# A change to a kernel

A Trainium2 kernel in raw Bass. Each change is traced through the code before it is run; then its result is given, and at the end why.

## The inputs

From the reference program:

~~~python
D_MODEL = 1024
BATCH = 1
SEQ = 512
DEPTH = 1
GRID_W = 64
CTX_LEN = 256
NA_HEADS = 8
NA_HEAD_DIM = 64
NA_WIDTH = NA_HEADS * NA_HEAD_DIM
NA_KH = 8
NA_KW = 16
NA_QB_W = 16
NA_KB_W = NA_QB_W + NA_KW
NA_NCB = GRID_W // NA_QB_W
HG_HEADS = 4
HG_DK = 128
HG_WIDTH = HG_HEADS * HG_DK
HG_CHUNK = 64
MIX_WIDTH = NA_WIDTH + HG_WIDTH
IN_COLS = 3 * NA_WIDTH + 5 * HG_WIDTH
PEER_HEADS = 8
PEER_NKEYS = 128
PEER_EXPERTS = PEER_NKEYS * PEER_NKEYS
PEER_TOPK = 16
PEER_DQ = 256
PEER_BLOCK = 128
N_MOD = 6
EPS = 1e-6
DEPTH_2 = 2
BLOCK = 128
RET_HEADS = 4
RET_DIM = 128
SB_HEADS = 8
SB_DIM = 64
DIFF_HEADS = 8
DIFF_DIM = 64
REL_BUCKETS = 32
REL_MAX_DIST = 128
D_FF = 2816
CONV_W = 3
ALPHA = (2 * DEPTH_2) ** 0.25
BETA = (8 * DEPTH_2) ** -0.25
LN_EPS = 1e-5
ROPE_BASE = 10000.0
RET_W = RET_HEADS * RET_DIM
SB_W = SB_HEADS * SB_DIM
EVEN_IN = 4 * RET_W + 3 * SB_W
EVEN_SPLITS = [RET_W, 2 * RET_W, 3 * RET_W, 4 * RET_W, 4 * RET_W + SB_W, 4 * RET_W + 2 * SB_W]
def setup_inputs(seed=0):
    out = dict(first_inputs(seed))
    for name, value in second_inputs(seed + 1).items():
        if name != "x":
            out[name + "_2"] = value
    return out
def setup_inputs(seed=0):
    import zlib
    import numpy as np
    out = dict(_drawn_inputs(seed))
    spreads = {}
    factors = {'b_mod': 4.555,
     'norm1': 4.495,
     'norm2': 13.128,
     'na_rpb': 8.0,
     'hg_lb': 4.556,
     'hg_norm': 5.717,
     'lam_q1_2': 8.0,
     'lam_k1_2': 8.0,
     'lam_q2_2': 42.44,
     'lam_k2_2': 33.528,
     'subln_g_2': 27.516,
     'conv_b_2': 6.339}
    for name, (base, spread) in spreads.items():
        noise = np.random.default_rng([zlib.crc32(name.encode()), seed]).standard_normal(out[name].shape)
        drawn = base * np.exp(spread * noise) if base else spread * noise
        out[name] = jnp.asarray(drawn.astype(out[name].dtype))
    for name, factor in factors.items():
        out[name] = (out[name] * factor).astype(out[name].dtype)
    return out
~~~

## The kernel

This version passes the check below. Parts that the changes do not touch are left out, as marked.

~~~python
from contextlib import ExitStack
import concourse.bass as bass
import numpy as np
from concourse import mybir
F32 = mybir.dt.float32
F32R = mybir.dt.float32r
U32 = mybir.dt.uint32
U8 = mybir.dt.uint8
ALU = mybir.AluOpType
ACT = mybir.ActivationFunctionType
AX = mybir.AxisListType
P = 128
D = 1024
KT = D // P
S = 512
C = 256
# ... lines 17 to 38 left out
NROW = 8
PARTS = [(0, 16 * a, 16 * b) for a, b in ((0, 1), (1, 2), (2, 4), (4, 8))] + [(j, 0, SLOTS) for j in range(1, TT)]
EXP_AT = [0, 0, 18, 36, 94, 184, 312]
EARLY, EARLY_IN_WQ, EARLY_FROM = 24, 18, 6
# ... lines 43 to 73 left out
NORM_FROM = {name: KT * j for j, name in enumerate(("h1", "hc", "h2", "x2", "x3", "x4", "x5", "out"))}
# ... lines 75 to 82 left out
def build(nc, t):
    ctx = ExitStack()
    place = {}
    with ctx:
# ... lines 87 to 95 left out
        def sem(name):
            return ctx.enter_context(nc.semaphore(name))
        RING = sb("RING", [P, NSLOT, BLK * P])
        RHI = sb("RHI", [P, NSLOT, BLK * P], F32R)
        XL, XC = sb("XL", [P, KT, S]), sb("XC", [P, KT, C])
# ... lines 101 to 105 left out
        MOD = sb("MOD", [P, 48, 2])
# ... lines 107 to 111 left out
        RHI_F = over("RHI", F32)
        PS = ctx.enter_context(nc.psum_tensor("PS", [P, 8 * 512], F32))
        PEER_UV = nc.dram_tensor("peer_uv", (NKEYS * NKEYS, 2 * D), F32, kind="Internal").ap()
        def bank(b, a=0, n=512):
            return PS[:, b * 512 + a:b * 512 + a + n]
        def ar(a, n):
            return AR[:, a:a + n]
        def par(name):
            a, n = PCOL[name]
            return PAR[:, a:a + n]
        s_in = sem("inputs_landed")
        w_landed = [sem(f"chunk_landed{j}") for j in range(NSLOT)]
        chunk_used = sem("chunk_used")
        phase = sem("phase_done")
        dve_step, act_step, pool_step = sem("vector_step"), sem("scalar_step"), sem("gpsimd_step")
# ... lines 127 to 133 stand in the diff
        def passing(eng, n):
            eng.drain().then_inc(phase, 1)
        class Steps:
            def __init__(self, eng, s):
                self.eng, self.s, self.n = eng, s, 0
            def done(self, ins):
                ins.then_inc(self.s, 1)
                self.n += 1
            def wait(self):
                self.eng.wait_ge(self.s, self.n)
        def weights(pe, c):
            pe.wait_ge(w_landed[c % NSLOT], 16 * (c // NSLOT + 1))
        def part(ring, c, a, n):
            return ring[:, c % NSLOT, a:a + n]
        def three_passes(out, stationary, moving, pe, start, stop):
# ... lines 149 to 160 left out
        VW = ar(12288, 4096).rearrange("p (a b) -> p a b", a=4)
        VC = ar(16384, 1024).rearrange("p (a b) -> p a b", a=4)
# ... lines 163 to 178 left out
        def rotary(eng, steps, src, dst, tmp):
            x1, x2 = (src.rearrange("p (n x) s -> p x n s", x=2)[:, x] for x in range(2))
# ... lines 181 to 206 left out
        HALVES = [slice(0, 64), slice(64, P)]
        NEGMAX, ROWSUM, ROWINV = (SMALL[:, 32 * j:32 * j + 32] for j in range(3))
        B = HLF[:, 0:3072]
        QE, AT, QK = [ar(0, 2048), ar(2048, 2048)], [ar(4096, 2048), ar(6144, 2048)], ar(8192, 2048)
# ... lines 211 to 233 left out
        EARLY_ROWS = [ar(28672, 2 * D), ar(24576, 2 * D), HLF[:, 0:2 * D], HLF[:, 2 * D:4 * D]]
        NEARLY = len(EARLY_ROWS)
# ... lines 236 to 267 left out
        DBY_POOL = 7
        s_bt, s_hm, masks_ready = sem("bias_table_landed"), sem("level_masks_landed"), sem("level_masks_ready")
        s_keys, s_even, s_strip = sem("keys_landed"), sem("even_tables_landed"), sem("strips_landed")
        cs_ready, mod_ready = sem("silu_c_ready"), sem("modulation_ready")
        mod_rows, mod_turned = sem("modulation_rows"), sem("modulation_turned")
        par_in, cs_filled = sem("parameters_landed"), sem("silu_c_filled")
        ctx_sq, ctx_sum, ctx_root, ctx_scaled = sem("ctx_sq"), sem("ctx_sum"), sem("ctx_root"), sem("ctx_scaled")
        n1 = {"use": 0, **{k: sem(f"n1_{k}") for k in ("sq", "sum", "root", "scaled")}}
        rms_sems = {k: sem(f"rms_{k}") for k in ("res", "sq", "sum", "root", "scaled")}
        n2, nf = ({"use": j, **rms_sems} for j in range(2))
        ln_sems = {k: sem(f"ln_{k}") for k in ("res", "sq", "sum", "root", "scaled", "mean", "dev")}
        ln = [{"use": j, **ln_sems} for j in range(4)]
        def after(eng, s, key, n, per):
            eng.wait_ge(s[key], s["use"] * per + n)
        v_turned, eye_ready = sem("v_turned"), sem("eye_ready")
        proj = [sem(f"proj{j}_evacuated") for j in range(3)]
# ... lines 284 to 297 stand in the diff
        tile_added = sem("tile_added")
        strip_split = sem("strips_split")
        sb_turned = sem("stick_breaking_halves_turned")
        rt = {k: sem(f"rt_{k}") for k in ("s", "d", "av", "o", "sum", "dev", "sq", "var", "root")}
        sb_const = sem("sb_constants_ready")
        st = {k: sem(f"sb_{k}") for k in ("z", "l", "read", "sp", "w", "a", "o", "ev")}
        up_sems = {k: sem(f"up_{k}") for k in ("c", "half", "evac", "sg", "full", "high", "act", "down")}
        up = [{"use": l, **up_sems} for l in range(2)]
        df = {k: sem(f"df_{k}") for k in ("lam", "lams", "lame", "late", "s", "max", "exp", "w", "t", "wt", "av", "o",
                                          "squares", "root", "scaled", "scaled_last", "turned")}
        dv_evac = sem("dv_evacuated")
        def copy_rows(eng, i, done):
            rows, x = slice(COPY_ROWS * (i // 2), COPY_ROWS * (i // 2 + 1)), i % 2
            eng.dma_start(PEER_UV[rows, D * x:D * x + D], t[("peer_u", "peer_v")[x]][rows]).then_inc(done, 16)
# ... lines 312 to 320 stand in the diff
            return bank(4 - 2 * (tt % 2) + k // 4, P * (k % 4), P)
        nc_block = ctx.enter_context(nc.Block())
        @nc_block.sync
        def _(sp):
            sp.dma_start(PAR[:], t["par"]).then_inc(par_in, 16)
            sp.dma_start(XL[:], t["xl"]).then_inc(s_in, 16)
            sp.dma_start(XC[:], t["xc"]).then_inc(s_in, 16)
            sp.dma_start(IDN[:], t["ident"]).then_inc(s_in, 16)
            sp.dma_start(ONES[:], t["ones"]).then_inc(s_in, 16)
            for c in range(FIRST["rq"]):
                if c >= NSLOT:
                    sp.wait_ge(chunk_used, c - NSLOT + 1)
                sp.dma_start(RING[:, c % NSLOT, :], t["wstream"][c]).then_inc(w_landed[c % NSLOT], 16)
                for i in COPIES_AFTER.get(c, ()):
                    copy_rows(sp, i, uv_copied)
            with sp.Fori(FIRST["rq"] // NSLOT, NCHUNK // NSLOT) as g:
# ... lines 337 to 345 stand in the diff
            late = iter(range(COPIES - POOL_COPIES, COPIES))
            barrier(pool, 1)
            pool.dma_start(BT, t["na_bias"]).then_inc(s_bt, 16)
            barrier(pool, 2)
            pool.dma_start(XCF, t["level_masks"]).then_inc(s_hm, 16)
            pool.wait_ge(s_bt, 16)
            for i in range(2 * NA_STEPS):
                pair, b = divmod(i // 2, NCB)
                h = 2 * pair + i % 2
                off = QB * b - KC0[b]
                if i >= 4:
                    pool.wait_ge(na["s"], i - 3)
                if i % 2 == 0:
                    copy_rows(pool, next(late), uv_copied_late)
                if i % 8 == 3:
# ... lines 361 to 366 left out
            pool.memset(MROWS[2], 0.0).then_inc(phase, 1)
            pool.wait_ge(phase, 4 * 3)
            for d in range(2):
                s = hg[d]
                pool.memset(AT[d], 0.0).then_inc(s["at"], 1)
                after(pool, s, "ready", 1, 1)
                for y in range(14):
                    m, half = 1 << (y // 2), y % 2
                    if y >= 2:
                        after(pool, s, "qk", y - 1, 14)
                    bv = B[:, 1024 * half:1024 * half + 1024].rearrange("p (n m) -> p n m", m=2 * m)
                    ev = EW[:, 1024 * half:1024 * half + 1024].rearrange("p (n m) -> p n m", m=2 * m)
                    lo, hi = slice(0, m), slice(m, 2 * m)
# ... lines 380 to 386 left out
                for n, b in enumerate(HG_BLOCKS):
                    if n in (2, 4):
                        after(pool, s, "qk", 13 if n == 2 else 14, 14)
                    u = slice(4 * b, 4 * b + 4)
# ... lines 391 to 396 left out
            pool.dma_start(KEYS, t["keys"]).then_inc(s_keys, 16)
            pool.wait_ge(chunk_used, FIRST["out"] + KT)
            for i in late:
                copy_rows(pool, i, uv_copied_late)
            barrier(pool, 7)
            pool.wait_ge(uv_copied, 16 * (COPIES - POOL_COPIES))
            pool.wait_ge(uv_copied_late, 16 * POOL_COPIES)
            for i, (tt, lo, hi) in enumerate(PARTS):
                pool.wait_ge(pk_idx, i + 1)
                for j in range(lo, hi):
                    n = SLOTS * tt + j
                    if n == 2:
                        pool.wait_ge(ht_full, 2 * TT)
                    if n == EARLY:
                        pool.wait_ge(chunk_used, FIRST["wq"] + 16)
                        pool.wait_ge(pk_s, 16)
                    if NEARLY <= n < EARLY:
                        pool.wait_ge(scaled_used, n - NEARLY + 1)
                    if n >= EARLY + NROW:
                        pool.wait_ge(row_scaled, n - NROW + 1)
                    pool.indirect_dma_start(row(n), None, PEER_UV,
                                            bass.IndirectOffsetOnAxis(ap=IDX[:, n:n + 1], axis=0)
                                            ).then_inc(row_signal(n)[0], 16)
            barrier(pool, 8)
            for dst, name in ((COS, "cos"), (SIN, "sin"), (ar(19456, 2048), "decay"), (ar(21504, 512), "sb_masks")):
                pool.dma_start(dst, t[name]).then_inc(s_even, 16)
            barrier(pool, 9)
            pool.wait_ge(proj[1], 8)
            pool.wait_ge(s_even, 64)
            rotary(pool, steps, RK, RKR, HCF)
            barrier(pool, 10)
            for src, turned in ((SBQ, SBQ_TURNED), (SBK, SBK_TURNED)):
                for r, to in zip(HALVES, HALVES[::-1]):
                    pool.dma_start(turned[to], src[r]).then_inc(sb_turned, 16)
            for n in range(11, 15):
                barrier(pool, n)
            pool.dma_start(STRIP, t["strips"]).then_inc(s_strip, 16)
            barrier(pool, 15)
            for h in range(DBY_POOL):
                pool.wait_ge(df["root"], h + 1)
                for ib in range(TT):
# ... lines 438 to 445 stand in the diff
                pe.wait_ge(x_split, SPLIT_FROM[name] + k + 1)
            def parts(c, k):
                return part(RHI, c, P * k, P), part(RLO, c, P * k, P)
            def tile(xs, k, cols=slice(None)):
                return [x[:, k, cols] for x in xs]
            def tiles(c, n, xs, name, to, free, base=0, xs2=None, to2=None, follow=None, lead=None, lag=2):
                together = 3 if base == 0 else 0
                if together:
                    pe.wait_ge(w_split, nth_split(c + together - 1) + 1)
                for k in range(KT if together else 0):
                    if lead is not None:
                        lead(k)
                    split(name, k)
                    for i in range(together):
                        mm = three_passes(to(i), parts(c + i, k), tile(xs, k), pe, k == 0, k == KT - 1)
# ... lines 461 to 465 left out
                for i in range(together, n):
                    pe.wait_ge(w_split, nth_split(c + i) + 1)
                    b = base + i
                    if b >= 3:
                        if isinstance(free, dict):
                            after(pe, free, "res", b - 2, KT)
                        else:
                            pe.wait_ge(free, b - 2)
                    for k in range(KT):
                        mm = three_passes(to(b), parts(c + i, k), tile(xs, k), pe, k == 0, k == KT - 1)
# ... lines 476 to 485 left out
            def token_tiles(c, stationary, first, free, base):
                if free is not None:
                    pe.wait_ge(free, base)
                for j in range(4):
                    pe.wait_ge(w_split, nth_split(c + j) + 1)
                    for i, (xs, cols) in enumerate(stationary):
# ... lines 492 to 497 left out
            def token_columns(n):
                return slice(P * n, P * n + P)
            def total(b, src, ready, n=S, piece=None):
                for k in range(KT):
                    if piece is not None:
                        pe.wait_ge(ready, piece * (k + 1))
                    mm = pe.matmul(bank(b, 0, n), ONES[:], src[:, k, :], start=(k == 0), stop=(k == KT - 1))
                return mm
            squares = ar(0, 4096).rearrange("p (k s) -> p k s", k=KT)
            def add_up(b, x, k, s, ready, total):
                after(pe, s, ready, k + 1, KT)
# ... lines 509 to 513 left out
            def mean(s):
                return lambda k: add_up(6, XL, k, s, "res", "mean")
# ... lines 516 to 559 left out
            for i in range(10):
                pe.wait_ge(free, b - 2)
                src, n = (VW, i) if i < 8 else (VC, i - 8)
                for a in range(4):
                    mm = pe.transpose(bank(b % 3, P * a, P), src[:, a, token_columns(n)], IDN[:])
# ... lines 565 to 574 left out
            def na_scores(t):
# ... lines 576 to 579 left out
                for x, r in enumerate(HALVES):
                    pe.matmul(bank(2 * (t % 2) + x, 256, 256), QT[r, pair, P * b:P * b + P], KC[r, pair, :],
                              start=True, stop=True)
                for x, r in enumerate(HALVES):
# ... lines 584 to 596 left out
            def na_values(t):
# ... lines 598 to 601 left out
                for j, w in enumerate((2 * b, 2 * b + 1, 8, 9)):
                    for x, r in enumerate(HALVES):
# ... lines 604 to 610 left out
                    na_scores(t + 1)
                if t >= 2:
                    na_values(t - 2)
                if 1 <= t <= NA_STEPS:
                    na_turn(t - 1)
            barrier(pe, 3)
            made = iter(range(32))
            def modulate(n):
                for _ in range(n):
                    i = next(made)
                    modulation(FIRST["mod2"], [i], 6 + i // 16)
            for d in range(2):
                s = hg[d]
                modulate(6)
                after(pe, s, "ready", 1, 1)
# ... lines 626 to 632 stand in the diff
                        lhs, rhs = (Z[d], HQ) if x < 2 else (QK, QK)
                        mm = pe.matmul(PS[:, a:a + P], lhs[:, a:a + P], rhs[:, a:a + P], start=True, stop=True)
                    mm.then_inc(s["a"], 1)
                    if x % 2 == 1:
                        modulate(1)
# ... lines 638 to 644 stand in the diff
                    for j in range(4):
                        a = 512 * b + P * j
                        mm = pe.transpose(PS[:, a:a + P], EW[:, a:a + P], IDN[:])
                    mm.then_inc(s["kt"], 1)
                after(pe, s, "kz", 6, 6)
                for j in range(5):
                    for h in range(HG_HEADS):
                        u, n = unit(d, j, h)
                        mm = pe.matmul(bank(j, P * h, P), Z[d][:, u * P:u * P + P], IV[:, n, P * h:P * h + P],
                                       start=True, stop=True)
                    mm.then_inc(s["u"], 1)
                barrier(pe, 4 + d)
            for h in range(HG_HEADS):
                for n in range(TT):
                    u = (TT * h + n) * P
                    for d in range(2):
                        pe.matmul(bank(h, P * n, P), IV[:, n, P * h:P * h + P], AT[d][:, u:u + P], start=(d == 0),
# ... lines 662 to 677 left out
            def turn_tokens(i):
                tt, half = divmod(i, 2)
                if i >= 3:
                    pe.wait_ge(ht_evac, i - 2)
                for j in range(4):
                    mm = pe.transpose(bank(3 + i % 3, P * j, P), HL[:, 4 * half + j, P * tt:P * tt + P], IDN[:])
# ... lines 684 to 727 left out
            def rt_scores(t):
# ... lines 729 to 731 left out
                for x in range(2):
                    a = 2 * pair + x
                    for y, r in enumerate(HALVES):
# ... lines 735 to 762 left out
            def sb_scores(h):
# ... lines 764 to 772 left out
                def diagonal(j):
                    score(j, SBK_TURNED, SBQ_TURNED, other, b, P * j, slice(P * j, P * j + P), j == 0)
                score(1, SBK, SBQ, own, b + 2, 0, slice(256, S), True)
                diagonal(0)
                score(0, SBK, SBQ, own, b + 1, 0, slice(128, S), True)
# ... lines 778 to 780 left out
                score(2, SBK, SBQ, own, b + 2, 256, slice(384, S), False).then_inc(st["z"], 1)
            def sb_weights(h):
                pe.wait_ge(sb_const, 1)
                pe.wait_ge(st["sp"], h + 1)
# ... lines 785 to 802 left out
            def sb_values(p):
# ... lines 804 to 806 left out
                for n, (j, at, a, w) in enumerate(((0, 0, 0, 128), (0, 128, 512, 384), (1, 128, 128, 128),
                                                   (1, 256, 896, 256), (2, 256, 256, 128), (2, 384, 1152, 128),
                                                   (3, 384, 384, 128))):
                    for y, r in enumerate(HALVES):
# ... lines 811 to 830 left out
            def ffn(l):
# ... lines 832 to 845 left out
                after(pe, u, "act", 4 + FT, FT)
                c, follow = FIRST[f"down{l}"], mean(ln[2 * l + 1])
                for k in range(KT):
                    if k >= 3:
                        after(pe, ln[2 * l + 1], "res", k - 2, KT)
# ... lines 851 to 887 left out
            def df_scores(i):
# ... lines 889 to 894 left out
                q, k = slice(P * ib, P * ib + P), slice(0, n)
                to = [bank(2 * (i % 2) + x, 0, n) for x in range(2)]
                for x in range(2):
                    for m, y in enumerate(STRIPS):
                        pe.matmul(to[x], IDN_R[:], y[h // 4][:, h % 4, S - n:S], start=(m == 0), stop=False)
                for a, b, last in ((DQH[:, h], DKH[h], False), (DQH[:, h], DKL[:, h], False), (DQL[:, h], DKH[h], True)):
                    for x in range(2):
                        r = slice(64 * x, 64 * x + 64)
                        mm = pe.matmul(to[x], a[r, q], b[r, k], start=False, stop=last)
# ... lines 904 to 934 left out
                if h < DBY_POOL:
                    pe.wait_ge(df["scaled"], h + 1)
                else:
                    pe.wait_ge(df["scaled_last"], h - DBY_POOL + 1)
                if h >= 3:
                    split("mix3", h - 3)
                for ib in range(TT):
                    mm = pe.transpose(bank(3 + h % 3, P * ib, P), DO[:, h, P * ib:P * ib + P], IDN[:])
                mm.then_inc(df["turned"], 1)
            keep_clock(0, 6)
            for h in range(2):
                turn_head(h)
            keep_clock(0, 8)
            tiles(FIRST["out_o"], KT, MIX3S, "mix3", main, ln[2], follow=mean(ln[2]), lead=lambda k: turn_head(k + 2))
            variance(ln[2])
# ... lines 950 to 956 stand in the diff
            def chunk(c):
                act.wait_ge(chunk_used, c + 1)
            def root(out, src, scale, eps):
                steps.done(act.activation(out, src, ACT.Ln, scale=scale, bias=par(eps)))
                steps.wait()
                return act.activation(out, out, ACT.Exp, scale=-0.5)
            def rms(s, gain, shift, to):
                act.preload_act_table_set(LN_EXP)
                for k in range(KT):
                    after(act, s, "res", k + 1, KT)
                    act.activation(ar(S * k, S), XL[:, k, :], ACT.Square).then_inc(s["sq"], 1)
                after(act, s, "sum", 1, 1)
                root(STAT[:], bank(6), 1.0 / D, "eps").then_inc(s["root"], 1)
                scale(s, gain, shift, to)
            def scale(s, gain, shift, to):
                for k in range(KT):
                    after(act, s, "scaled", k + 1, KT)
                    act.activation(to[:, k, :], HL[:, k, :], ACT.Identity, scale=gain(k), bias=shift(k)).then_inc(norm_out, 1)
            def layer_norm(s, g, b):
                act.preload_act_table_set(LN_EXP)
                for k in range(KT):
                    after(act, s, "dev", k + 1, KT)
                    act.activation(ar(S * k, S), HL[:, k, :], ACT.Square).then_inc(s["sq"], 1)
                after(act, s, "sum", 1, 1)
                root(STAT[:], bank(7), 1.0 / D, "ln_eps").then_inc(s["root"], 1)
                scale(s, lambda k: g[:, k:k + 1], lambda k: b[:, k:k + 1], XL)
            def evacuate_rows(n, c, b):
                chunk(c + 15)
                act.activation(MROWS[n], bank(b), ACT.Copy).then_inc(mod_rows, 1)
# ... lines 986 to 988 left out
            act.activation(SQ[:, 0:4096], XL[:].rearrange("p k s -> p (k s)"), ACT.Square).then_inc(n1["sq"], 1)
# ... lines 990 to 998 left out
            for k in range(KT):
                act.wait_ge(ctx_scaled, k + 1)
                act.activation(HC[:, k, :], HC[:, k, :], ACT.Identity, scale=A1[:, k, 1:2],
                               bias=MOD[:, k, 1:2]).then_inc(norm_out, 1)
# ... lines 1003 to 1005 left out
            def done(ins):
                ins.then_inc(free, 1)
            for i in range(4):
                chunk(FIRST["q"] + i)
                done(act.activation(QT[:, i, :].rearrange("p (b r c) -> p r b c", b=NCB, r=ROWS),
                                    bank(b % 3).rearrange("p (r b c) -> p r b c", r=ROWS, b=NCB), ACT.Copy,
                                    scale=0.125))
                b += 1
            for i in range(4):
                chunk(FIRST["k"] + i)
                act.activation(KL[:, i, :], bank(b % 3), ACT.Copy)
                done(act.activation(KC[:, i, :], bank(3 + b % 3, 0, C), ACT.Copy))
                b += 1
            for i in range(4):
                chunk(FIRST["v"] + i)
                for w in range(NCB):
                    act.activation(VW[:, i, 2 * P * w:2 * P * w + 2 * P].rearrange("p (r j) -> p r j", r=ROWS),
                                   bank(b % 3).rearrange("p (r w) -> p r w", r=ROWS)[:, :, KC0[w]:KC0[w] + KB], ACT.Copy)
                done(act.activation(VC[:, i, :], bank(3 + b % 3, 0, C), ACT.Copy))
# ... lines 1025 to 1029 left out
            for i in range(10):
                act.wait_ge(v_turned, i + 1)
                done(act.activation(V[:, i, :], bank(b % 3), ACT.Copy))
# ... lines 1033 to 1035 left out
            for d, name in enumerate(("zf", "zb")):
# ... lines 1037 to 1042 left out
            for i in range(6):
                done(act.activation(IV[:, i, :], bank(i), ACT.Copy))
# ... lines 1045 to 1051 left out
            for t in range(NA_STEPS + 2):
                if t >= 2:
                    for x in range(2):
# ... lines 1055 to 1057 left out
                        act.activation(NPT[x], bank(4 + x), ACT.Copy).then_inc(na["pt"], 1)
                if t < NA_STEPS:
                    for x in range(2):
                        i = 2 * t + x
                        act.wait_ge(na["max"], i + 1)
                        if t >= 2:
                            act.wait_ge(na["t"], i - 3)
                        act.activation(NP_[i % 4], bank(2 * (t % 2) + x), ACT.Exp, bias=NEGMAX[:, i:i + 1],
                                       accum_out=ROWSUM[:, i:i + 1]).then_inc(na["exp"], 1)
            barrier(act, 3)
            for d in range(2):
                s = hg[d]
                if d == 0:
                    act.activation(EW, Z[0], ACT.Ln).then_inc(s["lf"], 1)
                after(act, s, "ready", 1, 1)
                act.activation(QE[d], B[:, 0:2048], ACT.Exp).then_inc(s["qe"], 1)
# ... lines 1074 to 1084 stand in the diff
                        act.activation(e, e, ACT.Exp).then_inc(s["e"], 1)
                    if n >= 2:
                        b = HG_BLOCKS[n - 2]
                        after(act, s, "kt", n - 1, 6)
                        act.activation(Z[d][:, 512 * b:512 * b + 512], bank(b), ACT.Copy).then_inc(s["kz"], 1)
                if d == 0:
                    act.activation(EW, Z[1], ACT.Ln).then_inc(s["lf"], 1)
                barrier(act, 4 + d)
            for h in range(HG_HEADS):
                act.wait_ge(ho["o"], h + 1)
                act.activation(HLF[:, 512 * h:512 * h + 512], bank(h), ACT.Copy)
                act.activation(HLF[:, 2048 + 512 * h:2560 + 512 * h], bank(h), ACT.Square).then_inc(ho["sq"], 1)
            for h in range(HG_HEADS):
                act.wait_ge(ho["sum"], h + 1)
                root(EW[:, 512 * h:512 * h + 512], bank((4, 5, 1, 0)[h]), 1.0 / P, "eps").then_inc(ho["root"], 1)
            evacuate_rows(1, FIRST["mod2"], 6)
# ... lines 1101 to 1108 left out
            def scores_out(q):
                for i in range(2 * q, 2 * q + 2) if q < TT else ():
                    tt, half = divmod(i, 2)
                    act.wait_ge(ht_full, i + 1)
                    act.activation(HT[:, tt, 512 * half:512 * half + 512], bank(3 + i % 3), ACT.Copy).then_inc(ht_evac, 1)
                act.wait_ge(pk_s, q + 1)
                act.activation(SCALL[:, :, q, :], bank(6 + q % 2).rearrange("p (t b) -> p t b", t=TT),
                               ACT.Copy).then_inc(pk_sc, 1)
            def scale_pair(n):
                for i, (tt, lo, hi) in enumerate(PARTS):
                    if n == SLOTS * tt + lo:
                        act.wait_ge(gate_ready, i + 1)
                act.wait_ge(dotted, n + 2)
                act.activation(GA[:, n:n + 2], RAW[:, n:n + 2], ACT.Gelu).then_inc(gelu, 1)
                act.wait_ge(gelu, n // 2 + 1)
                for x in range(2):
                    act.activation(WEIGHT[:, n + x:n + x + 1], GA[:, n + x:n + x + 1], ACT.Copy,
                                   scale=GATE[:, n + x:n + x + 1]).then_inc(weight_ready, 1)
                for x in range(2):
                    act.wait_ge(weight_ready, n + x + 1)
                    if EARLY <= n < EARLY + NSCALED:
                        act.wait_ge(scaled_used, EARLY if x or n > EARLY else EARLY - 1)
                    elif n >= EARLY:
                        act.wait_ge(scaled_used, n + x - NSCALED + 1)
                    act.activation(scaled_row(n + x), row(n + x)[:, D:2 * D], ACT.Copy,
                                   scale=WEIGHT[:, n + x:n + x + 1]).then_inc(row_scaled, 1)
            for i in range(16):
# ... lines 1136 to 1138 left out
                act.activation(Q2[:, i % 4, :], bank(i % 3), ACT.Copy).then_inc(wq_evac, 1)
# ... lines 1140 to 1152 left out
            rms(nf, lambda k: par("norm_f")[:, k:k + 1], lambda k: 0.0, XL)
# ... lines 1154 to 1156 left out
            for name, dst, func, by in (("rq", RQ, ACT.Copy, 1.0), ("rk", RK, ACT.Copy, 1.0), ("rg", RG, ACT.Silu, 1.0),
                                        ("sq", SBQ, ACT.Copy, 0.125), ("sk", SBK, ACT.Copy, 1.0)):
# ... lines 1159 to 1162 left out
            for name, dst, first in (("rv", RV, 4), ("sv", SV, 0)):
                chunk(FIRST[name] + 3)
                for i in range(TT):
                    act.activation(dst[:, i, :], bank(first + i), ACT.Copy).then_inc(free, 1)
            barrier(act, 10)
            act.preload_act_table_set(LN_EXP)
            for h in range(RET_HEADS):
                act.wait_ge(rt["av"], 2 * TT * (h // 2) + 2 * TT - 1 + h % 2)
                act.activation(RO[:, h, :], bank(3 + h % 2), ACT.Copy).then_inc(rt["o"], 1)
# ... lines 1172 to 1178 left out
            wide = lambda a: PS[:, a * 512:(a + 2) * 512].rearrange("p (n s) -> p n s", n=2)[:, :, 0:384]
# ... lines 1180 to 1230 left out
            for x in range(2):
                chunk(FIRST["dv"] + 4 * x + 3)
                for i in range(TT):
                    act.activation(DV[:, i, 512 * x:512 * x + 512], bank(4 - 4 * x + i), ACT.Copy).then_inc(dv_evac, 1)
# ... lines 1235 to 1241 left out
            for i in range(n_df + 4):
# ... lines 1243 to 1251 left out
                if 2 <= i < n_df + 2:
                    k = i - 2
                    n = P * (k % TT + 1)
                    act.wait_ge(df["t"], k + 1)
                    if k >= 2:
                        act.wait_ge(df["av"], k - 1)
                    act.activation(DWT[k % 2][:, 0:n], bank(4 + k % 2, 0, n), ACT.Copy).then_inc(df["wt"], 1)
                if i >= 4:
                    k = i - 4
                    act.wait_ge(df["av"], k + 1)
                    act.activation(DO[:, k // TT, P * (k % TT):P * (k % TT) + P], bank(6 + k % 2, 0, P), ACT.Copy,
                                   scale=DRI[:, 2 * k:2 * k + 1]).then_inc(df["o"], 1)
                if i >= 10 and (i - 10) % TT == 0:
                    head_root((i - 10) // TT)
            for h in range((n_df - 7) // TT + 1, DIFF_HEADS):
                head_root(h)
# ... lines 1268 to 1274 stand in the diff
            def split_chunk(c, g=0, per=0):
                hi, lo, x = (r[:, c % NSLOT, :] for r in (RHI, RLO, RING))
                n = nth_split(c)
                dve.wait_ge(w_landed[c % NSLOT], g * (16 * per // NSLOT) + 16 * (c // NSLOT + 1))
                dve.tensor_copy(hi, x).then_inc(w_high, 1)
                dve.wait_ge(w_high, g * per + (n + 1))
                dve.tensor_tensor(lo, x, hi.bitcast(F32), ALU.subtract).then_inc(w_split, 1)
            ahead = NSLOT - 1
            def first_chunks(name):
                for c in range(ahead):
                    split_chunk(FIRST[name] + c)
            def chunks(name, done=0):
                for c in range(done, dict(SECTIONS)[name]):
                    split_chunk(FIRST[name] + c)
            def split_tile(x, hi, lo, to, n=1):
                steps.done(dve.tensor_copy(hi, x))
                steps.wait()
                dve.tensor_tensor(lo, x, hi.bitcast(F32), ALU.subtract).then_inc(to, n)
            def split_norm(name, k, x, parts):
                dve.wait_ge(norm_out, NORM_FROM[name] + k + 1)
# ... lines 1295 to 1298 left out
            def finish(s, src, name, x, parts):
                after(dve, s, "root", 1, 1)
                for k in range(KT + 2):
                    if k < KT:
                        dve.tensor_tensor(HL[:, k, :], src[:, k, :], STAT[:], ALU.mult).then_inc(s["scaled"], 1)
                    if k >= 2 and name is not None:
                        split_norm(name, k - 2, x, parts)
            def normed(s, name, x, parts):
                finish(s, XL, name, x, parts)
            def layer_norm(s, early, name, x, parts):
                after(dve, s, "mean", 1, 1)
                for k in range(KT):
                    dve.scalar_tensor_tensor(HL[:, k, :], bank(6), -1.0 / D, XL[:, k, :], ALU.mult,
# ... lines 1312 to 1319 left out
            for k in range(KT):
                dve.tensor_tensor(HL[:, k, :], XL[:, k, :], STAT[:], ALU.mult).then_inc(n1["scaled"], 1)
# ... lines 1322 to 1381 left out
            for d in range(2):
                s = hg[d]
                after(dve, s, "lf", 1, 1)
# ... lines 1385 to 1389 left out
                after(dve, s, "qe", 1, 2)
                dve.tensor_tensor(QE[d], QE[d], HQ, ALU.mult)
                after(dve, s, "at", 1, 1)
                def take(x):
                    lv, a = x // 2, 1024 * (x % 2)
                    after(dve, s, "a", x + 1, 16)
                    mask = HM[:, (8 * d + lv) * P:(8 * d + lv + 1) * P].unsqueeze(1).to_broadcast([P, 8, P])
                    dve.copy_predicated(AT[d][:, a:a + 1024].rearrange("p (u t) -> p u t", u=8), mask,
                                        PS[:, a:a + 1024].rearrange("p (u t) -> p u t", u=8)).then_inc(s["p"], 1)
                take(0)
                for y in range(14):
                    m, a = 1 << (y // 2), 1024 * (y % 2)
                    view = lambda x: x[:, a:a + 1024].rearrange("p (n m) -> p n m", m=2 * m)
                    lo, hi = slice(0, m), slice(m, 2 * m)
                    qs, ks = (hi, lo) if d == 0 else (lo, hi)
                    after(dve, s, "e", y + 1, 20)
                    after(dve, s, "a", y + 1, 16)
# ... lines 1407 to 1416 stand in the diff
                after(dve, s, "qe", 2, 2)
                for j in range(5):
                    after(dve, s, "u", j + 1, 5)
                    upd = bank(j).rearrange("p (h v) -> p h v", h=HG_HEADS)
                    if j == 0:
                        steps.done(dve.tensor_copy(SS[d][:, :, slot(d, 0), :], upd))
                    else:
                        for h in range(HG_HEADS):
                            u = unit(d, j, h)[0]
                            steps.done(dve.scalar_tensor_tensor(SS[d][:, h, slot(d, j), :], SS[d][:, h, slot(d, j - 1), :],
                                                                EB[d][:, u:u + 1], upd[:, h, :], ALU.mult, ALU.add))
                    steps.wait()
                barrier(dve, 4 + d)
            split_mix(*range(4))
            for h in range(HG_HEADS):
# ... lines 1432 to 1444 left out
            for k in range(KT):
# ... lines 1446 to 1448 left out
                dve.scalar_tensor_tensor(XL[:, k, :], bank(k % 3), MOD[:, 16 + k, 0:1], XL[:, k, :], ALU.mult,
# ... lines 1450 to 1454 left out
            def dots(k):
                for n in range(dots_made[0], dots_made[0] + k):
                    dve.wait_ge(*row_signal(n))
                    u = row(n)[:, 0:D]
                    dve.scalar_tensor_tensor(u, u, 1.0, HT[:, n // SLOTS, :], ALU.mult, ALU.mult,
                                             accum_out=RAW[:, n:n + 1]).then_inc(dotted, 1)
# ... lines 1461 to 1485 left out
            def best_pairs(i, between):
# ... lines 1487 to 1492 left out
                heads, cols = range(h0, h1), slice(lo, hi)
                both = slice(2 * lo, 2 * hi)
# ... lines 1495 to 1535 left out
                for x, e in enumerate((eq, eq2)):
# ... lines 1537 to 1544 left out
                one = slice(SLOTS * tt + lo, SLOTS * tt + hi)
# ... lines 1546 to 1578 left out
            def add_tile(tt, done):
                dve.wait_ge(scaled_used, SLOTS * (tt + 1))
                for k in range(KT):
                    x = XL[:, k, P * tt:P * tt + P]
                    ins = dve.scalar_tensor_tensor(x, sum_bank(tt, k), MOD[:, 40 + k, 0:1], x,
                                                   ALU.mult, ALU.add)
                    done(k, ins)
            def whole_tile(k, ins):
                if k == KT - 1:
                    ins.then_inc(tile_added, 1)
            for tt in range(TT):
                if tt + 1 < TT:
                    if tt == 0:
                        dve.wait_ge(scaled_used, EARLY)
# ... lines 1593 to 1599 left out
            add_tile(TT - 1, lambda k, ins: ins.then_inc(nf["res"], 1))
            first_chunks("rq")
            normed(nf, "x2", XL, X2S)
# ... lines 1603 to 1630 left out
            wide = lambda a: PS[:, a * 512:(a + 2) * 512].rearrange("p (n s) -> p n s", n=2)[:, :, 0:384]
# ... lines 1632 to 1637 left out
            for h in range(SB_HEADS):
# ... lines 1639 to 1648 left out
                split_tile(x, SBS[h % 2][0][:], SBS[h % 2][1][:], st["sp"])
# ... lines 1650 to 1654 left out
            def residual(s, c, n_chunks, split, tile_end, ready, *norm):
                for k in range(KT):
# ... lines 1657 to 1660 left out
                    dve.scalar_tensor_tensor(XL[:, k, :], XL[:, k, :], ALPHA, bank(k % 3), ALU.mult, ALU.add
# ... lines 1662 to 1666 left out
            def ffn(l, *norm):
                u, cw, c0 = up[l], PCOL["conv_w"][0] + 3 * 2 * FT * l, FIRST[f"up{l}"]
                def pair(g, j):
                    for x in (2 * j, 2 * j + 1):
                        split_chunk(c0 + x + ahead, g, BLK)
                        dve.wait_ge(u["c"], g * BLK + (2 * FT * l + x + 1))
                        dve.scalar_tensor_tensor(HL[:, x, 1:S], bank(x % 4, 0, S - 1),
                                                 PAR[:, bass.ds(g * BLK + (cw + 2 * FT + x), 1)], HL[:, x, 1:S],
                                                 ALU.mult, ALU.add).then_inc(u["half"], 1)
                        dve.wait_ge(u["half"], g * BLK + (2 * FT * l + x + 1))
# ... lines 1677 to 1691 left out
                def ready(k):
# ... lines 1693 to 1695 left out
                    else:
                        tiles = [(FT * n + FT - 1) % BLK != BLK - 1 for n in range(KT)]
                        after(dve, u, "down", sum(tiles[:k + 1]), sum(tiles))
# ... lines 1699 to 1702 left out
            mix_out("out_e", ln[0], lambda: first_chunks("up0"), "x3", XL, XFS)
            barrier(dve, 13)
            ffn(0, lambda: first_chunks("dq"), "x4", XL, X4S)
# ... lines 1706 to 1729 left out
            for i in range(n_df + 5):
                if i < n_df:
                    n = P * (i % TT + 1)
                    dve.wait_ge(df["s"], i + 1)
                    both = PS[:, 1024 * (i % 2):1024 * (i % 2) + 1024].rearrange("p (x s) -> p x s", x=2)
# ... lines 1735 to 1757 left out
                if n_df - ahead <= i < n_df:
                    split_chunk(FIRST["out_o"] + i - (n_df - ahead))
            for h in range(DBY_POOL, DIFF_HEADS):
                dve.wait_ge(df["root"], h + 1)
                for ib in range(TT):
                    o = DO[:, h, P * ib:P * ib + P]
                    ins = dve.tensor_scalar(o, o, DROOT[:, TT * h + ib:TT * h + ib + 1], None, ALU.mult)
                ins.then_inc(df["scaled_last"], 1)
            for h in range(DIFF_HEADS):
                hi, lo = (x[:, h, :] for x in MIX3S)
                dve.wait_ge(df["turned"], h + 1)
                steps.done(dve.tensor_scalar(hi, bank(3 + h % 3), SUBG, None, ALU.mult))
                steps.wait()
                dve.scalar_tensor_tensor(lo, bank(3 + h % 3), SUBG, hi.bitcast(F32), ALU.mult, ALU.subtract
                                         ).then_inc(x_split, 1)
# ... lines 1773 to 1779 stand in the diff
    return w.reshape(4, 2, P, 512).transpose(0, 2, 1, 3).reshape(4, P, BLK * P)
def down_chunks(w):
    blocks = w.reshape(FT, P, KT, P).transpose(2, 0, 1, 3).reshape(FT, BLK, P, P)
    return blocks.transpose(0, 2, 1, 3).reshape(FT, P, BLK * P)
def columns(v):
    return np.moveaxis(v.reshape(-1, P), 1, 0)
def constants():
    f = np.float32
    i = np.arange(P)
    t = {"ident": np.eye(P, dtype=f), "ones": np.ones((P, P), f)}
    masks = np.zeros((P, 2, 8, P), f)
    for d in range(2):
        masks[:, d, 0] = np.eye(P)
        for lv in range(1, 8):
            m = 1 << (lv - 1)
# ... lines 1795 to 1822 left out
def layout(a):
# ... lines 1824 to 1847 left out
    for j, name in enumerate(("lam_q1_2", "lam_k1_2", "lam_q2_2", "lam_k2_2")):
# ... lines 1849 to 1882 left out
~~~

## The check

Each version is built for the chip and then run in the instruction-level simulator with its race detector on. The run must end, and the outputs must be finite and agree with the reference within bounds. A version can fail by a data race, a semaphore race, a deadlock, NaN or inf, wrong values, a read of memory that it has not written, or a refusal by the build. The simulator fills memory that was never written with NaN and refuses most reads of bytes that still belong to an earlier tile.

## Change 1, to the kernel above

~~~diff
--- before.py
+++ after.py
@@ -127,7 +127,7 @@
         w_high, w_split = sem("chunk_high_parts"), sem("chunk_split")
         x_split = sem("activations_split")
         norm_out = sem("norm_out")
-        s_out = sem("output_written")
+        s_out = [sem(f"output_written{j}") for j in range(KT // 2)]
         def barrier(eng, n):
             eng.drain().then_inc(phase, 1)
             eng.wait_ge(phase, 4 * n)
@@ -284,14 +284,14 @@
         na = {k: sem(f"na_{k}") for k in ("bias", "s", "max", "exp", "p", "t", "pt", "av", "o", "inv")}
         lb_ready = sem("lower_bound_ready")
         hg_sems = {k: sem(f"hg_{k}") for k in ("f", "lf", "ready", "qe", "at", "d", "e", "qk", "a", "p", "kd", "kt",
-                                               "kz", "u")}
+                                               "kz", "u", "block")}
         hg = [{"use": d, **hg_sems} for d in range(2)]
+        HG_TAKES = 12
         ho = {k: sem(f"ho_{k}") for k in ("o", "sq", "sum", "root")}
         wq_evac, ht_full, ht_evac = sem("wq_evacuated"), sem("ht_full"), sem("ht_evacuated")
         pk_s, pk_sc, pk_top, pk_exp, pk_idx = (sem(f"pk_{k}") for k in ("s", "sc", "top", "exp", "idx"))
         uv_copied, uv_copied_late = sem("peer_uv_copied"), sem("peer_uv_copied_late")
         row_landed = [sem(f"row_landed{j}") for j in range(NROW)]
-        early_landed = [sem(f"early_row_landed{j}") for j in range(NEARLY)]
         dotted = sem("rows_dotted")
         gelu, weight_ready, gate_ready = sem("gelu"), sem("weight_ready"), sem("gate_ready")
         row_scaled, scaled_used = sem("row_scaled"), sem("scaled_row_used")
@@ -312,9 +312,7 @@
         def row(n):
             return EARLY_ROWS[n % NEARLY] if n < EARLY else ROWS_UV[n % NROW]
         def row_signal(n):
-            if n < EARLY:
-                return early_landed[n % NEARLY], 16 * (n // NEARLY + 1)
-            return row_landed[n % NROW], 16 * ((n - EARLY) // NROW + 1)
+            return row_landed[n % NROW], 16 * (n // NROW + 1)
         def scaled_row(n):
             return row(n)[:, D:2 * D] if n < EARLY else SCALED[n % NSCALED]
         def sum_bank(tt, k):
@@ -337,9 +335,11 @@
                 for j in range(NSLOT):
                     sp.wait_ge(chunk_used, g * NSLOT + (j - NSLOT + 1))
                     sp.dma_start(RING[:, j, :], t["wstream"][g * NSLOT + j]).then_inc(w_landed[j], 16)
-            sp.wait_ge(phase, 4 * 17)
-            sp.dma_start(t["out"], XL[:]).then_inc(s_out, 16)
-            sp.wait_ge(s_out, 16)
+            for j, s in enumerate(s_out):
+                sp.wait_ge(norm_out, NORM_FROM["out"] + 2 * j + 2)
+                sp.dma_start(t["out"][:, 2 * j:2 * j + 2], XL[:, 2 * j:2 * j + 2, :]).then_inc(s, 16)
+            for s in s_out:
+                sp.wait_ge(s, 16)
         @nc_block.gpsimd
         def _(pool):
             steps = Steps(pool, pool_step)
@@ -438,8 +438,7 @@
                     o = DO[:, h, P * ib:P * ib + P]
                     ins = pool.tensor_scalar(o, o, DROOT[:, TT * h + ib:TT * h + ib + 1], None, ALU.mult)
                 ins.then_inc(df["scaled"], 1)
-            for n in range(16, 18):
-                barrier(pool, n)
+            barrier(pool, 16)
         @nc_block.tensor
         def _(pe):
             def split(name, k):
@@ -626,7 +625,10 @@
                 for x in range(16):
                     half = x % 2
                     if x >= 2:
-                        after(pe, s, "p", x - 1, 16)
+                        if x - 2 < HG_TAKES:
+                            after(pe, s, "p", x - 1, HG_TAKES)
+                        else:
+                            after(pe, s, "block", x - 1 - HG_TAKES, 16 - HG_TAKES)
                         after(pe, s, "qk", x - 1, 14)
                     for u in range(8):
                         a = (8 * half + u) * P
@@ -638,7 +640,7 @@
                 keep_clock(5, 6)
                 for n, b in enumerate(HG_BLOCKS):
                     if n == 2:
-                        after(pe, s, "p", 16, 16)
+                        after(pe, s, "block", 16 - HG_TAKES, 16 - HG_TAKES)
                     if 2 <= n < 5:
                         keep_clock(3, 2)
                     after(pe, s, "kd", n + 1, 6)
@@ -950,7 +952,6 @@
             passing(pe, 16)
             keep_clock(5, 15)
             ffn(1)
-            barrier(pe, 17)
         @nc_block.scalar
         def _(act):
             steps = Steps(act, act_step)
@@ -1074,11 +1075,27 @@
                 last = P - 1 if d == 0 else 0
                 act.activation(EB[d].unsqueeze(2), B.rearrange("p (u s) -> p u s", u=24)[:, :, last:last + 1],
                                ACT.Exp).then_inc(s["qe"], 1)
+                def block(x):
+                    m, half = 1 << (x // 2 - 1), x % 2
+                    after(act, s, "a", x + 1, 16)
+                    to = AT[d][:, 1024 * half:1024 * half + 1024].rearrange("p (u t) -> p u t", u=8)
+                    src = PS[:, 1024 * half:1024 * half + 1024].rearrange("p (u t) -> p u t", u=8)
+                    for a in range(0, P, 2 * m):
+                        r, c = slice(a, a + m), slice(a + m, a + 2 * m)
+                        r, c = (r, c) if d == 0 else (c, r)
+                        ins = act.activation(to[r, :, c], src[r, :, c], ACT.Copy)
+                    ins.then_inc(s["block"], 1)
                 for y in range(14):
                     after(act, s, "d", y + 1, 20)
                     e = EW[:, 1024 * (y % 2):1024 * (y % 2) + 1024]
                     act.activation(e, e, ACT.Exp).then_inc(s["e"], 1)
+                    if y == 12:
+                        block(12)
+                        block(13)
                 for n in range(6 + 2):
+                    if n == 2:
+                        block(14)
+                        block(15)
                     if n < 6:
                         after(act, s, "d", 15 + n, 20)
                         e = EW[:, 512 * HG_BLOCKS[n]:512 * HG_BLOCKS[n] + 512]
@@ -1268,7 +1285,6 @@
             layer_norm(ln[2], ln_params("ln1_g", 1), ln_params("ln1_b", 1))
             barrier(act, 16)
             ffn(1)
-            barrier(act, 17)
         @nc_block.vector
         def _(dve):
             steps = Steps(dve, dve_step)
@@ -1407,10 +1423,9 @@
                     dve.tensor_tensor(view(QK)[:, :, qs], view(EW)[:, :, qs], view(HQ)[:, :, qs], ALU.mult)
                     dve.tensor_tensor(view(QK)[:, :, ks], view(EW)[:, :, ks], view(Z[d])[:, :, ks],
                                       ALU.mult).then_inc(s["qk"], 1)
-                    take(y + 1)
+                    if y + 1 < HG_TAKES:
+                        take(y + 1)
                 for n, b in enumerate(HG_BLOCKS):
-                    if n == 2:
-                        take(15)
                     e, z = (x[:, 512 * b:512 * b + 512] for x in (EW, Z[d]))
                     after(dve, s, "e", 15 + n, 20)
                     dve.tensor_tensor(e, e, z, ALU.mult).then_inc(s["kd"], 1)
@@ -1773,7 +1788,6 @@
             mix_out("out_o", ln[2], lambda: first_chunks("up1"), "x5", XL, XFS)
             barrier(dve, 16)
             ffn(1, lambda: None, None, None, None)
-            barrier(dve, 17)
 def feature_chunks(w):
     return w.reshape(KT, P, -1, P).transpose(2, 1, 0, 3).reshape(-1, P, BLK * P)
 def token_chunks(w):
~~~

### Trace

1. The hunks, in order.
- `s_out` becomes four semaphores.
- `hg_sems` gains "block", and `HG_TAKES = 12` appears.
- `early_landed` is deleted, and `row_signal` uses `row_landed[n % NROW]` for every row.
- sync stores `XL` in four pieces on `norm_out`, and barrier 17 goes on all engines.
- PE waits on "p" per 12 and on "block" per 4.
- ACT gains `block(x)` for x = 12..15, reading PSUM banks 0-3 and writing `AT[d]`.
- DVE takes stop at 11, and `take(15)` goes.

2. Output. `NORM_FROM["out"]` is 8*7 = 56. The four waits are 58, 60, 62, 64. The last layer norm runs `scale(..., XL)`, whose activation for tile k increments `norm_out` as the (57+k)th. The increment is attached to the engine instruction, so it marks completion, and ScalarE is strict FIFO. At j = 0 tiles 0 and 1 are final, at j = 3 tiles 6 and 7. Nothing printed writes `XL` afterwards. The slices `t["out"][:, 2j:2j+2]` and `XL[:, 2j:2j+2, :]` agree if the output has XL's layout, as the old whole-tensor copy had. Each semaphore has one DMA and is waited at 16. This closes.

3. Barrier 17. Its only printed dependent was `sp.wait_ge(phase, 4 * 17)`, which is also gone. Pool keeps barrier 16, the number the others reach (PE through `passing(pe, 16)`). No later phase wait is printed. Closed.

4. "p" counts. `take(0)` plus `take(y + 1)` for y = 0..10 gives 12 increments per direction, matching `HG_TAKES`. PE at x = 2 waits p >= 1, at x = 13 waits p >= 12. At x = 14 it waits block >= 1, at x = 15 block >= 2, and at n == 2 block >= 4. With d = 1, offsets are 12 and 4. ACT makes four blocks per direction. Counts agree.

5. Can ACT and DVE both be writing one half of AT? `block(12)` waits a >= 13. PE issues x = 12 only after p >= 11, which is `take(10)`, the last take on half 0. `block(13)` waits a >= 14, after p >= 12, which is `take(11)`, last on half 1. The Pool memset precedes the takes through `s["at"]`. Banks: `block(12)` reads banks 0-1 while PE's x = 13 writes banks 2-3; x = 14 rewrites 0-1 only after block >= 1. No bank is shared at one time.

6. Operands of `block`. x = 12, 13: m = 32, row starts 0 and 64 for d = 0, 32 and 96 for d = 1. x = 14, 15: m = 64, start 0 or 64. These are quadrant starts, one instruction takes at most 64 partitions, and source and destination use the same rows. ScalarE may read PSUM. The host mask uses m = `1 << (lv - 1)`: 32 for level 6, 64 for level 7. For d = 0 queries are `hi`, keys `lo`; AT has keys on partitions (`IV` is stationary against `AT[d]`), so rows low and columns high match. For d = 1 they swap. The values match the predicated copy.

7. Could the ACT order close a cycle? After exp y = 12 (e = 13), `block(12)` needs a = 13, which needs qk >= 11 and p >= 11. `block(13)` needs a = 14, hence qk >= 12, hence e >= 12, already given. Exp y = 13 follows. `block(14)` needs a = 15, hence qk >= 13 and block >= 1; `block(15)` needs qk >= 14 and block >= 2. All depend on earlier ACT work. PE's n = 0 and 1 transposes need kd from e = 15 and 16, made before n == 2. PE's n = 2 waits block = 4, and ACT makes it before waiting on kt. No cycle.

8. Row semaphores. `NEARLY` = 4, `NROW` = 8, `EARLY` = 24. Row n now signals `row_landed[n % 8]` and DVE waits for `16 * (n // 8 + 1)`. Row 4 is waited at 16, row 12 at 32, row 20 at 48, row 28 at 64, all on `row_landed[4]`. The totals are right. Is each earlier DMA on a semaphore known to be consumed before the next one is issued?

9. Early rows. Row 12 is issued after `scaled_used >= 9`, so rows 0..8 have been used and row 4 has landed. Row 20 waits `scaled_used >= 17`, so row 12 has landed. Row 23 waits `scaled_used >= 20`: rows 0..19 used. These close. For n >= 32 the wait is `row_scaled >= n - 7`, which covers row n - 8. These close too.

10. The seam, rows 24..31. `NEARLY <= n < EARLY` is false and `n >= EARLY + NROW` is false. The printed waits are `pk_idx >= 2` (rows 16..31 lie in one part) and, at row 24, `chunk_used` and `pk_s >= 16`. Rows 24..27 share semaphores with rows 16..19, which `scaled_used >= 20` covers. Rows 28..31 share with rows 20..23, which nothing printed covers. Pool issues row 23, then 24..31 with no wait on the landing or dotting of 20..23.

11. Could `pk_s >= 16` cover it indirectly? It counts PE's key scores. Its DVE-side dependencies are partly in left-out lines. `EARLY_IN_WQ` = 18 suggests only rows 0..17 are dotted in the query section. More directly, a wait at row 24 would have to imply that row 22 and row 23 landed. Those rows were issued only after rows 18 and 19 were used; no printed line makes a score depend on them.

12. Consequence. `row_landed[4]` is at 32 after rows 4 and 12. Row 20 and row 28 may both be in flight. DVE does `wait_ge(row_landed[4], 48)` for row 20. A DMA's 16 increments come from independent SDMA engines, so twelve from row 20 and four from row 28 also reach 48. The Trainium skill's DMA page describes this: two in-flight DMAs on one semaphore can satisfy the wait before the first has fully landed, and queue order does not help. DVE then reads `row(20)[:, 0:D]` with part of it stale. The deleted `early_landed` kept these apart: rows 20..23 counted there, rows 28..31 on `row_landed`.

13. Weighing. The output pieces, barrier removal and ACT blocks close. The surviving fault is at rows 20..23 against 28..31: a wait of 48 that increments of two unordered DMAs can meet. A detector should report it as a semaphore race, ahead of any stale value. The remaining doubt is a left-out line tying `pk_s` or `chunk_used` to those rows. The forecast is a semaphore race.

Verdict before the run: it fails with a semaphore race (chance of passing: 10 in 100).

### Result

The version failed with a semaphore race.

~~~text
SemaphoreRace: Pool (I-779) increments semaphore 199:row_landed4 from 48 to 64 and is not ordered after DVE (I-21764)'s wait for it >= 48, which can be met by Pool (I-750) (incremented it to 48) and also by this update: on hardware the wait may pass after either.
~~~

## Trying a fix

Steps 10 to 12 already found this fault. The Pool increment from 48 to 64 (I-779) is row 28's DMA on `row_landed4`, I-750 is row 20's, and I-21764 is the DVE wait for 48 in `dots`. Rows 28..31 need a wait for the dots of rows 20..23; `dotted` supplies it without new semaphores.

~~~diff
--- before.py
+++ after.py
@@ -413,4 +413,6 @@
                     if NEARLY <= n < EARLY:
                         pool.wait_ge(scaled_used, n - NEARLY + 1)
+                    if EARLY + NEARLY <= n < EARLY + NROW:
+                        pool.wait_ge(dotted, n - NROW + 1)
                     if n >= EARLY + NROW:
                         pool.wait_ge(row_scaled, n - NROW + 1)
~~~

Row 28 now waits for `dotted` at 21, and rows 29..31 for 22..24. DVE reaches each count only after its wait on the earlier row's landing, so the shared increment comes later. Dots go in row order and rows 20..27 are already issued, so no cycle shows. The risk is a left-out dependence of those dots on later Pool work, or a second fault hidden in the ACT blocks or the split output. Passing looks likely. Chance of passing: 85 in 100.

The patched version passed the check.

The run confirms that the wait on `dotted` clears the reported race and that no other fault shows in the check; the patched version was not run on a chip. The patch cures the fault and leaves every part of change 1 in place. It gives up issuing the gathers of rows 28 to 31 before the dots of rows 20 to 23. A wait on `dotted` is not the only cure. A Pool wait for the earlier row's full count on the same semaphore, 48 before row 28, would order the shared increment after the increments that DVE counts. This was not run.

## Why change 1 failed

The rule comes from the message, and the Trainium skill's DMA page supports it: two DMAs in flight on one semaphore can fill each other's count, and stale partitions were observed on trn2. In the starting kernel the deleted `early_landed` kept rows below 24 on other semaphores. With change 1 a chip could dot partly landed rows; this kernel was not run on one.

The trace in hindsight. Step 10 decided the case by finding that no printed wait covers rows 20 to 23 when rows 28 to 31 are issued; step 12 turned that into 32 + 12 + 4 = 48. Step 11 rested partly on a guess from `EARLY_IN_WQ` and on left-out DVE lines; the result settles that neither `pk_s` nor `chunk_used` orders row 28 after row 20's wait. The patched version keeps the output pieces and the ACT blocks, so the check accepts what steps 2 to 7 examined. Step 7 did not examine which banks the first two `HG_BLOCKS` transposes write, whose list is left out.

To carry over. To the point: when two groups of DMAs are merged onto one set of semaphores and a wait names one DMA's count rather than the total of all that can be in flight, check at the seam that each new DMA is issued only after the wait for the previous DMA on its semaphore has passed, or after that DMA's full count is otherwise known to have arrived; correct totals are not enough.
